# A change to a kernel

A Trainium2 kernel in Tile. Each change is traced through the code before it is run; then its result is given, and at the end why.

## The inputs

From the reference program:

~~~python
D_MODEL = 1024
BATCH = 1
SEQ = 256
DEPTH = 2
N_MIXERS = 2
N_POOL_GROUPS = 4
POOL_GROUP = D_MODEL // N_POOL_GROUPS
POOL_WINDOWS = (2, 4, 8, 16)
N_HEADS = 16
QK_NOPE = 64
QK_ROPE = 32
V_HEAD = 64
Q_LORA = D_MODEL // 4
KV_LORA = D_MODEL // 8
ROPE_THETA = 10000.0
D_FF = 11 * D_MODEL // 4
Q_BLOCK = 128
EPS = 1e-6
N_MOD = 9
N_POOL_LAYERS = (DEPTH + 1) // 2
N_MLA_LAYERS = DEPTH // 2
ATTN_SCALE = (QK_NOPE + QK_ROPE) ** -0.5
kernel_name = "hybrid_pool_mla_macaron_encoder"
_drawn_inputs = setup_inputs
def setup_inputs(seed: int = 0) -> dict:
    key = jax.random.key(seed)
    ks = jax.random.split(key, 20)
    n = jax.random.normal
    f32 = jnp.float32
    return {
        "x": n(ks[0], (BATCH, SEQ, D_MODEL), f32),
        "c": n(ks[1], (BATCH, D_MODEL), f32),
        "ada_w": n(ks[2], (DEPTH, D_MODEL, N_MOD * D_MODEL), f32) * (0.5 * D_MODEL ** -0.5),
        "ada_b": n(ks[3], (DEPTH, N_MOD * D_MODEL), f32) * 0.01,
        "norm_g": 1.0 + 0.05 * n(ks[4], (DEPTH, 6, D_MODEL), f32),
        "ffn_w_in": n(ks[5], (DEPTH, 2, D_MODEL, 2 * D_FF), f32) * D_MODEL ** -0.5,
        "ffn_w_out": n(ks[6], (DEPTH, 2, D_FF, D_MODEL), f32) * D_FF ** -0.5,
        "pool_w": n(ks[7], (N_POOL_LAYERS, N_POOL_GROUPS, POOL_GROUP, POOL_GROUP), f32) * POOL_GROUP ** -0.5,
        "pool_b": n(ks[8], (N_POOL_LAYERS, N_POOL_GROUPS, POOL_GROUP), f32) * 0.01,
        "pool_scale": 1.0 + 0.05 * n(ks[9], (N_POOL_LAYERS, D_MODEL), f32),
        "mla_w_in": n(ks[10], (N_MLA_LAYERS, D_MODEL, Q_LORA + KV_LORA + QK_ROPE), f32) * D_MODEL ** -0.5,
        "mla_q_norm": 1.0 + 0.05 * n(ks[11], (N_MLA_LAYERS, Q_LORA), f32),
        "mla_kv_norm": 1.0 + 0.05 * n(ks[12], (N_MLA_LAYERS, KV_LORA), f32),
        "mla_w_uq": n(ks[13], (N_MLA_LAYERS, Q_LORA, N_HEADS, QK_NOPE + QK_ROPE), f32) * Q_LORA ** -0.5,
        "mla_w_uk": n(ks[14], (N_MLA_LAYERS, KV_LORA, N_HEADS, QK_NOPE), f32) * KV_LORA ** -0.5,
        "mla_w_uv": n(ks[15], (N_MLA_LAYERS, KV_LORA, N_HEADS, V_HEAD), f32) * KV_LORA ** -0.5,
        "mla_w_o": n(ks[16], (N_MLA_LAYERS, N_HEADS * V_HEAD, D_MODEL), f32) * (N_HEADS * V_HEAD) ** -0.5,
    }
def setup_inputs(seed=0):
    import zlib
    import numpy as np
    out = dict(_drawn_inputs(seed))
    spreads = {}
    factors = {'pool_b': 4.215, 'mla_q_norm': 5.6}
    for name, (base, spread) in spreads.items():
        noise = np.random.default_rng([zlib.crc32(name.encode()), seed]).standard_normal(out[name].shape)
        drawn = base * np.exp(spread * noise) if base else spread * noise
        out[name] = __import__('jax').numpy.asarray(drawn.astype(out[name].dtype))
    for name, factor in factors.items():
        out[name] = (out[name] * factor).astype(out[name].dtype)
    return out
~~~

## The kernel

This version passes the check below. Parts that the changes do not touch are left out, as marked.

~~~python
import math
from contextlib import ExitStack
import numpy as np
import concourse.bass as bass
import concourse.tile as tile
from concourse import mybir
from concourse.masks import make_identity
from concourse._compat import with_exitstack
F32 = mybir.dt.float32
F32R = mybir.dt.float32r
AF = mybir.ActivationFunctionType
ALU = mybir.AluOpType
AX = mybir.AxisListType
P = 128
D = 1024
S = 256
NT = S // P
KD = D // P
# ... lines 19 to 56 left out
):
    nc = tc.nc
    PSUM = bass.MemoryType.PSUM
    cpool = ctx.enter_context(tc.tile_pool(name="const", bufs=1))
    hlp = ctx.enter_context(tc.tile_pool(name="hl", bufs=N_HL))
    rawp = ctx.enter_context(tc.tile_pool(name="raw", bufs=N_RAW))
    rowp = ctx.enter_context(tc.tile_pool(name="row", bufs=2))
    smallp = ctx.enter_context(tc.tile_pool(name="small", bufs=2))
    statp = ctx.enter_context(tc.tile_pool(name="stat", bufs=4))
    psum = ctx.enter_context(tc.tile_pool(name="psum", bufs=2, space=PSUM))
# ... lines 67 to 70 left out
    def tr_tile(name):
        return psum.tile([P, 512], F32, tag="tr", name=name)
    def acc_tile(t, name):
        return [psum.tile([P, 512], F32, tag=f"acc{t}{hf}", name=f"{name}_{hf}", bufs=1) for hf in range(2)]
    def hT_tile(t, part, name):
        return rowp.tile([P, KD, P], F32R, tag=f"hT{part}{t}", name=name, bufs=1)
# ... lines 77 to 80 left out
        nc.tensor.matmul(ps, lhsT=lh, rhs=rh, start=first, stop=False)
        nc.tensor.matmul(ps, lhsT=lh, rhs=rl, start=False, stop=False)
        nc.tensor.matmul(ps, lhsT=ll, rhs=rh, start=False, stop=last)
    def warm(n, tag, bufs):
        scratch = psum.tile([P, 512], F32, tag=tag, name="warm", bufs=bufs)
        def more(n):
            for _ in range(n):
                nc.tensor.matmul(scratch[:, 0:P], lhsT=ident, rhs=ident, start=True, stop=True)
        more(n)
        return more
    c_col = cpool.tile([P, KD], F32, name="c_col")
    nc.sync.dma_start(c_col, c_in.rearrange("o (p k) -> p (o k)", k=KD))
# ... lines 93 to 95 left out
    ident = cpool.tile([P, P], F32, name="ident")
    make_identity(nc, ident)
# ... lines 98 to 104 left out
    sc = cpool.tile([P, KD], F32, name="sc")
# ... lines 106 to 110 left out
    def load_columns(parts, base):
        rows = rowp.tile([P, 512], F32, tag="bc", name="rows", bufs=4)[:, :P]
        n = 0
        for ap in parts:
            r = ap.shape[0]
            nc.sync.dma_start(rows[n : n + r, :], ap)
            n += r
        def turn():
            ps = tr_tile("ps_cols")
            nc.tensor.transpose(ps[:, :n], rows[:n, :], ident[:n, :n])
# ... lines 121 to 133 left out
    class Bulk:
# ... lines 135 to 143 left out
        def index(self, key):
            return next((i for i, t in enumerate(self.tasks) if t[0] == key), -1)
# ... lines 146 to 216 left out
    def ada_vector(layer, m, finish, hold=None, prefetch=None):
        st = {}
        wv = ada_w[layer].rearrange("(p k) n -> p k n", k=KD)
# ... lines 220 to 233 left out
                    st["acc"] = rowp.tile([P, D], F32, tag="acc", name=f"aacc{layer}{m}", bufs=3)
# ... lines 235 to 244 left out
    def ada_half(layer, m, hf, accs, pieces=(1, 1)):
        st = {}
        wv = ada_w[layer].rearrange("(p k) n -> p k n", k=KD)
        c0 = m * D + hf * 512
        def load(q):
            def go():
                raw = raw_tile(f"adah{m}{hf}{q}")
                rv = raw.rearrange("p (k n) -> p k n", k=4)
                for k in range(0, 4, 4 // pieces[q]):
                    ks = slice(k, k + 4 // pieces[q])
# ... lines 255 to 261 left out
                    accs[m] = rowp.tile([P, D], F32, tag="acc", name=f"aacc{layer}{m}", bufs=3)
# ... lines 263 to 274 left out
    def finish_cols(layer, m, js=range(KD)):
        def go(acc, ps=None):
            ps = tr_tile(f"ps_mod{layer}{m}") if ps is None else ps
            j0, n = js[0], len(js)
            for j in js:
# ... lines 280 to 286 left out
            if (layer, m) not in mods:
                mods[layer, m] = cpool.tile([P, KD], F32, name=f"mod{layer}{m}")
            col = mods[layer, m][:, j0 : j0 + n]
            b = C_B + layer * 72 + m * KD + j0
            def after():
                nc.vector.tensor_add(col, ps[:, j0 : j0 + n], cols[:, b : b + n])
                if m % 3 == 1:
                    g = (layer * 6 + 2 * (m // 3)) * KD + j0
                    nc.vector.scalar_tensor_tensor(col, col, 1.0, cols[:, g : g + n], op0=ALU.add, op1=ALU.mult)
            return after
        return go
    def finish_turned(layer, m):
        def parts(acc):
            def part(hf):
                ps = tr_tile(f"ps_turn{layer}{m}{hf}")
                for j in range(4):
                    c0 = (hf * 4 + j) * P
                    nc.tensor.transpose(ps[:, j * P : (j + 1) * P], acc[:, c0 : c0 + P], ident)
                if hf == 0:
                    mods[layer, m] = cpool.tile([P, KD], F32, name=f"mod{layer}{m}")
                col = mods[layer, m]
                def after():
                    nc.vector.reduce_sum(col[:, hf * 4 : hf * 4 + 4], ps.rearrange("p (j q) -> p j q", j=4), axis=AX.X)
                    if hf == 1:
                        b = C_B + layer * 72 + m * KD
                        nc.vector.tensor_add(col, col, cols[:, b : b + KD])
                        if m % 3 == 1:
                            g = (layer * 6 + 2 * (m // 3)) * KD
                            nc.vector.scalar_tensor_tensor(
                                col, col, 1.0, cols[:, g : g + KD], op0=ALU.add, op1=ALU.mult
# ... lines 317 to 331 left out
    def gate(layer, sub, hold=None, in_parts=True):
        m = 3 * sub + 2
        rows = []
        def prefetch():
            for hf in range(2):
# ... lines 337 to 339 left out
                ):
                    r = rowp.tile([P, 512], F32, tag="bc", name="bc", bufs=4)
                    nc.sync.dma_start(r, ap.to_broadcast([P, 512]))
                    rows.append(r)
        def half(acc, dst, hf, ps, halves=None, staged=None):
            sl = slice(hf * 512, (hf + 1) * 512)
# ... lines 346 to 348 left out
            else:
                for i, part in enumerate(halves):
# ... lines 351 to 353 left out
            def after():
                nc.vector.tensor_add(dst[:, sl], ps if staged is None else dst[:, sl], rows[2 * hf])
                nc.vector.scalar_tensor_tensor(
                    dst[:, sl], dst[:, sl], 1.0, rows[2 * hf + 1], op0=ALU.add, op1=ALU.mult
# ... lines 358 to 362 left out
        def finish(acc, banks, staged=None):
# ... lines 364 to 383 left out
    def rstd(ss, k):
        ms = statp.tile([P, 1], F32, tag="ms", name="ms")
        nc.vector.scalar_tensor_tensor(ms, ss[:, 0:1], float(k * EPS), ss[:, 1:2], op0=ALU.add, op1=ALU.add)
        r = statp.tile([P, 1], F32, tag="r", name="r")
# ... lines 388 to 394 left out
    def post_sq(y, weight):
        ss = statp.tile([P, 2], F32, tag="ss", name="ss")
        for hf in range(2):
# ... lines 398 to 408 left out
    def post_add(t, y, norm, G, last=False):
        r, tmp, early = norm
        s2 = None if last else statp.tile([P, 2], F32, tag="ss", name="s2")
        for hf in range(2):
            sl = slice(hf * 512, (hf + 1) * 512)
# ... lines 414 to 432 left out
    def turn_half(t, hf, xr, ps=None):
        ps = tr_tile(f"ps_h{t}{hf}") if ps is None else ps
        for j in range(4):
            kk = hf * 4 + j
            nc.tensor.transpose(ps[:, j * P : (j + 1) * P], xr[:, kk * P : (kk + 1) * P], ident)
        return ps
    def mod_half(t, hf, ps, hT, layer, sub, on_act):
# ... lines 440 to 444 left out
        bsl = slice(hf * 4, hf * 4 + 4)
# ... lines 446 to 478 left out
    class FFN:
        def __init__(self, layer, fi):
            self.layer, self.fi = layer, fi
            self.wi, self.wo = {}, {}
# ... lines 483 to 504 left out
        def task_out(self, c):
            wo = ffn_w_out[self.layer, self.fi].rearrange("(a p) d -> p a d", p=P)
            st = []
            def load():
                raw = raw_tile(f"wo{c}")
                nc.sync.dma_start(raw.rearrange("p (a d) -> p a d", a=2), wo[:, 2 * c : 2 * c + 2, :])
                st.append(raw)
            def put(h, lo):
                self.wo[c] = (h.rearrange("p (a d) -> p a d", a=2), lo.rearrange("p (a d) -> p a d", a=2))
            return (("wo", self.layer, self.fi, c), load, *split_work(f"wo{c}", st, put))
        def plan(self, ada, first_chunk=0, extra_out=None, last=NCH - 1):
            ada = list(ada)
            slots = list(range(max(2, first_chunk - 1), last))
            per = {c: len(ada) * (i + 1) // len(slots) - len(ada) * i // len(slots) for i, c in enumerate(slots)}
# ... lines 519 to 538 left out
        def high_out(self, c):
            bulk.high(("wo", self.layer, self.fi, c))
        def need_out(self, c):
            bulk.until(("wo", self.layer, self.fi, c))
        def mm_in(self, ps, c, t, hT, ks):
            hh, hl = hT
            for k in ks:
                wh, wl = self.wi[c, k // 4]
                mm3(ps, hh[:, k, :], hl[:, k, :], wh[:, k % 4, :], wl[:, k % 4, :], k == 0, k == KD - 1)
# ... lines 548 to 553 left out
        def inn(self, c, t, hT, mid=nop):
            ps = psum.tile([P, 512], F32, tag="in", name=f"in{c}{t}")
            self.mm_in(ps, c, t, hT, range(4))
            mid()
            self.mm_in(ps, c, t, hT, range(4, KD))
            return ps
        def tr(self, c, t):
            g = self.st[c, t]
            ps = tr_tile(f"ps_g{c}{t}")
            for a in range(2):
                nc.tensor.transpose(ps[:, a * P : (a + 1) * P], g[:, a * P : (a + 1) * P], ident)
# ... lines 565 to 568 left out
        def outt(self, c, t, mid=nop):
# ... lines 570 to 573 left out
            wh, wl = self.wo[c]
            parts = [
                (lhs, rhs, a, hf, c == 0 and a == 0 and i == 0, c == NCH - 1 and a == 1 and i == 2)
                for a in range(2)
                for i, (lhs, rhs) in enumerate(((gh, wh), (gh, wl), (gl, wh)))
# ... lines 579 to 582 left out
            for i, (lhs, rhs, a, hf, f, l) in enumerate(parts):
                if i == 6:
                    mid()
                nc.tensor.matmul(
                    acc[hf], lhsT=lhs[:, a, :], rhs=rhs[:, a, hf * 512 : (hf + 1) * 512], start=f, stop=l
                )
        def head(self, hT0, chain1):
# ... lines 590 to 599 left out
            wo0 = ("wo", self.layer, self.fi, 0)
# ... lines 601 to 604 left out
            self.tr(0, 0)
# ... lines 606 to 609 left out
            ps = self.inn(0, 1, hT1, lambda: self.tr(1, 0))
            self.act(ps, 0, 1)
            self.outt(1, 0)
            self.tr(0, 1)
# ... lines 614 to 619 left out
        def head_first(self, hT, h0, halves):
            pss = {}
            for c in range(3):
                if c > 0:
                    a = acc_tile(c - 1, f"first{c}")
                for t in range(NT):
                    pss[c, t] = psum.tile([P, 512], F32, tag="in", name=f"in0{t}") if c == 0 else a[t]
# ... lines 627 to 634 left out
            def rest(c, t):
                if c == 0:
                    hh, hl = hT[t]
                    wh, wl = self.wi[0, 1]
                    for lh, w in ((hh, wh), (hl, wh), (hh, wl)):
                        for k in range(4, KD):
                            nc.tensor.matmul(
                                pss[c, t], lhsT=lh[:, k, :], rhs=w[:, k % 4, :], start=False,
                                stop=lh is hh and w is wl and k == KD - 1,
                            )
                else:
                    self.mm_in(pss[c, t], c, t, hT[t], range(4, KD))
# ... lines 647 to 654 left out
            self.tr(0, 0)
# ... lines 656 to 658 left out
            self.tr(0, 1)
            self.act(pss[1, 1], 1, 1)
            rest(2, 0)
            self.tr(1, 0)
# ... lines 663 to 665 left out
            self.tr(1, 1)
# ... lines 667 to 670 left out
            self.tr(2, 0)
# ... lines 672 to 675 left out
        def unit(self, c, t, hT):
# ... lines 677 to 685 left out
            self.tr(*self.pend_tr[0])
# ... lines 687 to 695 left out
        def tail(self, hT, post0, pre0, after, next_weights, nxt=None, between=nop, between2=(nop, nop), silu_done=nop):
# ... lines 697 to 704 left out
            self.tr(c10, 0)
# ... lines 706 to 710 left out
            self.tr(c9, 1)
# ... lines 712 to 720 left out
            def mid():
                self.tr(c10, 1)
# ... lines 723 to 730 left out
    def pool_task():
# ... lines 732 to 738 left out
        def put(h, lo):
            pool_st["w"] = (h.rearrange("p (k n) -> p k n", k=KD), lo.rearrange("p (k n) -> p k n", k=KD))
# ... lines 741 to 748 left out
    def pool_map(t, hT):
        hh, hl = hT
        wh, wl = pool_st["w"]
        z = pool_st["z"][:, t * D : (t + 1) * D]
        copies = []
        for hf in range(2):
            ps = psum.tile([P, 512], F32, tag="in", name=f"z{t}{hf}")
            for g in range(2):
                for a in range(2):
                    k = hf * 4 + g * 2 + a
                    mm3(
                        ps[:, g * GW : (g + 1) * GW], hh[:, k, :], hl[:, k, :], wh[:, k, :], wl[:, k, :],
                        a == 0, a == 1,
                    )
            sl = slice(hf * 512, (hf + 1) * 512)
# ... lines 764 to 766 left out
        acc = acc_tile(t, f"accp{t}")
        for hf in range(2):
# ... lines 769 to 776 left out
    def pool_mix(acc, t, tt, groups=range(NG)):
# ... lines 778 to 785 left out
    def pool_scale_rows(t, acc, halves=(0, 1)):
# ... lines 787 to 789 left out
        for hf in halves:
            sl = slice(hf * 512, (hf + 1) * 512)
            nc.vector.tensor_mul(y[:, sl], acc[hf], pool_st["bs"][:, D + hf * 512 : D + (hf + 1) * 512])
        return [y[:, 0:512], y[:, 512:1024]]
    mla = {}
    def mla_tasks():
# ... lines 796 to 804 left out
        for q in range(2):
            add(
# ... lines 807 to 811 left out
                lambda h, lo, q=q: mla.__setitem__(
# ... lines 813 to 822 left out
        add("mukv", fill_ukv, 2048, lambda h, lo: mla.__setitem__("ukv", (h, lo)))
        for q in range(2):
            add(
# ... lines 826 to 828 left out
                lambda h, lo, q=q: mla.__setitem__(("uq", q), (h, lo)),
            )
        wov = mla_w_o.rearrange("(j p) d -> p j d", p=P)
        for q in range(4):
            add(
# ... lines 834 to 838 left out
                lambda h, lo, q=q: mla.__setitem__(
                    ("wo", q), (h.rearrange("p (j d) -> p j d", j=2), lo.rearrange("p (j d) -> p j d", j=2))
                ),
            )
    def mla_consts():
        mla["ktab"] = cpool.tile([P, NT, 64], F32, name="ktabs")
        nc.sync.dma_start(mla["ktab"], ktab)
    def mla_query_consts():
        mla["qtab"] = [smallp.tile([P, S], F32, tag="sil", name=f"qtab{a}") for a in range(2)]
        for a in range(2):
            nc.sync.dma_start(mla["qtab"][a], qtab[:, a, :])
    def mla_latents(t, hT, mid=nop):
        hh, hl = hT
        ps = psum.tile([P, 512], F32, tag="in", name=f"lat{t}")
        for k in range(KD):
            if k == 4:
                mid()
            wh, wl = mla["win", k // 4]
            mm3(ps[:, :WIN_COLS], hh[:, k, :], hl[:, k, :], wh[:, k % 4, :], wl[:, k % 4, :], k == 0, k == KD - 1)
        return ps
    def mla_latents_sq(t, ps):
        junk = rowp.tile([P, 512], mybir.dt.bfloat16, tag="junk", name="junk", bufs=1)
        ss = statp.tile([P, 2], F32, tag="ss", name="ss")
# ... lines 862 to 864 left out
        kr = statp.tile([P, 64], F32, tag="kr", name="kr", bufs=2)
        nc.vector.tensor_mul(kr, ps[:, QL + KVL : WIN_COLS], mla["ktab"][:, t, :])
# ... lines 867 to 872 left out
    def mla_latents_norm(t, ps, ss, cn):
        ms = statp.tile([P, 2], F32, tag="ms2", name="ms2")
        nc.vector.tensor_scalar(ms, ss, EPS, None, op0=ALU.add)
        r = statp.tile([P, 2], F32, tag="r2", name="r2")
# ... lines 877 to 881 left out
    def mla_latT(t, cn):
        if t == 0:
            lats = [rowp.tile([P, D], F32R, tag="acc", name=f"latT{i}", bufs=3) for i in range(2)]
            mla["latT"] = lats
        lq, lk = mla["latT"]
        ts = slice(t * P, (t + 1) * P)
# ... lines 888 to 892 left out
        for j in (2, 3, 0, 1):
            nc.tensor.transpose(pt[:, j * P : (j + 1) * P], cn[:, j * P : (j + 1) * P], ident)
# ... lines 895 to 900 left out
        split(ckh[:, ts], ckl[:, ts], cs[:, 2 * P : 3 * P])
        split(krh[:, ts], krl[:, ts], pt[:, 3 * P :])
        split(cqh[:, :, ts], cql[:, :, ts], cs[:, : 2 * P].rearrange("p (k q) -> p k q", k=2))
        mla.update(cq=(cqh, cql), ck=(ckh, ckl), kr=(krh, krl))
    def mla_values(t):
        ckh, ckl = mla["ck"]
        uh, ul = mla["ukv"]
        ts = slice(t * P, (t + 1) * P)
        v = rowp.tile([P, D], F32, tag=f"hTH{t}", name=f"v{t}", bufs=1)
        mla["v", t] = v
        copies = []
        pss = acc_tile(1, f"v{t}")
        for hf in range(2):
            sl = slice(hf * 512, (hf + 1) * 512)
            wsl = slice(1024 + hf * 512, 1024 + (hf + 1) * 512)
            ps = pss[hf]
            mm3(ps, ckh[:, ts], ckl[:, ts], uh[:, wsl], ul[:, wsl], True, True)
# ... lines 918 to 920 left out
    def preload(func):
        t = statp.tile([P, 1], F32, tag="preload", name="preload")
        nc.scalar.activation(t, mhalf, func)
    def mla_heads(during_act, during):
        cqh, cql = mla["cq"]
        ckh, ckl = mla["ck"]
        uh, ul = mla["ukv"]
        kt = [
            rowp.tile([P, KD, P], F32R, tag=f"hTL{s}", name=f"kT{s}", bufs=1)
# ... lines 930 to 933 left out
        def rotary_keys(s):
            for x, kr_x in enumerate(mla["kr"]):
                nc.vector.tensor_copy(kt[s][64:128, 0, x, :], kr_x[64:128, :].bitcast(F32))
                nc.scalar.copy(kt[s][0:64, 1, x, :], kr_x[0:64, :].bitcast(F32))
        oTh = hl_tile("oTH").rearrange("p (j q) -> p j q", j=KD)
        oTl = hl_tile("oTL").rearrange("p (j q) -> p j q", j=KD)
        mla["o"] = (oTh, oTl)
# ... lines 941 to 947 left out
        def pe_k(h):
            pr = h // 2
            ps = tr_tile(f"ps_k{pr}")
            wsl = slice(pr * P, (pr + 1) * P)
            mm3(ps[:, :S], uh[:, wsl], ul[:, wsl], ckh, ckl, True, True)
            st["k", pr] = ps
        def k_high(h):
            pr, s = h // 2, (h // 2) % 2
            for o in range(2):
                b = slice(o * 64, o * 64 + 64)
                nc.scalar.copy(kt[s][b, o, 0, :], st["k", pr][b, :S])
        def k_low(h):
            pr, s = h // 2, (h // 2) % 2
            ps = st.pop(("k", pr))
            for o in range(2):
                b = slice(o * 64, o * 64 + 64)
                nc.vector.tensor_sub(kt[s][b, o, 1, :], ps[b, :S], kt[s][b, o, 0, :].bitcast(F32))
        def pe_q(h):
            ps = tr_tile(f"ps_q{h}")
            wsl = slice(h * P, (h + 1) * P)
            for k in range(2):
                wh, wl = mla["uq", k]
                mm3(ps[:, :S], wh[:, wsl], wl[:, wsl], cqh[:, k, :], cql[:, k, :], k == 0, k == 1)
            st["q", h] = ps
        def q_mod(h):
            qm = smallp.tile([P, S], F32, tag="g", name=f"qm{h}")
            nc.vector.tensor_mul(qm, st["q", h][:, :S], mla["qtab"][h % 2])
# ... lines 975 to 983 left out
        def pe_s(h):
            s = (h // 2) % 2
            qh, ql = st.pop(("q", h))
            ps = psum.tile([P, 512], F32, tag="in", name=f"s{h}")
            for t in range(NT):
                ts = slice(t * P, (t + 1) * P)
                mm3(
                    ps[:, t * S : (t + 1) * S], qh[:, ts], ql[:, ts], kt[s][:, h % 2, 0, :], kt[s][:, h % 2, 1, :],
                    True, True,
                )
            st["s", h] = ps
        def s_max(h):
            nm = statp.tile([P, 2], F32, tag="nm", name=f"nm{h}")
            nc.vector.reduce_max(nm, st["s", h].rearrange("p (t k) -> p t k", t=2), axis=AX.X, negate=True)
            st["nm", h] = nm
        def s_exp(h):
            ps, nm = st.pop(("s", h)), st.pop(("nm", h))
            p = rowp.tile([P, 512], F32, tag="hs", name=f"p{h}", bufs=4)
            sm = statp.tile([P, 2], F32, tag="sm", name=f"sm{h}")
            for t in range(NT):
                nc.scalar.activation(
                    p[:, t * S : (t + 1) * S], ps[:, t * S : (t + 1) * S], AF.Exp, bias=nm[:, t : t + 1],
                    accum_out=sm[:, t : t + 1],
                )
            st["p", h] = (p, sm)
        def p_norm(h):
            p, sm = st["p", h]
            rs = statp.tile([P, 2], F32, tag="rs", name=f"rs{h}")
            nc.vector.reciprocal(rs, sm)
            nc.gpsimd.tensor_scalar(p[:, 0:S], p[:, 0:S], rs[:, 0:1], None, op0=ALU.mult)
            nc.vector.tensor_scalar(p[:, S : 2 * S], p[:, S : 2 * S], rs[:, 1:2], None, op0=ALU.mult)
            st["p", h] = p
        def pe_pt(h):
            p = st.pop(("p", h))
            ps = att(0, h) if h < LATE else tr_tile(f"pt{h}")
            pv = ps.rearrange("p (k q) -> p k q", k=2)
            for kk in range(2):
                for t in range(NT):
                    nc.tensor.transpose(
                        pv[:, kk, t * P : (t + 1) * P], p[:, t * S + kk * P : t * S + (kk + 1) * P], ident
                    )
            st["pt", h] = ps
        def pt_copy(h):
            if h % 2 == 0:
                st["pT", h // 2] = rowp.tile([P, 2, 2, S], F32, tag="xr", name=f"pT{h // 2}")
            nc.scalar.copy(st["pT", h // 2][:, h % 2], st.pop(("pt", h)).rearrange("p (k q) -> p k q", k=2))
        def pe_pv(h):
            pr = h // 2
            pT = st.pop(("pT", pr))
            ps = (att(1, pr) if h < LATE + 1 else psum.tile([P, 512], F32, tag="in", name=f"pv{h}"))[:, 0:S]
            for kk in range(2):
                for o in range(2):
                    nc.tensor.matmul(
                        ps[o * 64 : o * 64 + 64, :],
                        lhsT=mla["v", kk][:, pr * P + o * 64 : pr * P + o * 64 + 64],
                        rhs=pT[:, o, kk, :],
                        start=kk == 0,
                        stop=kk == 1,
                    )
            st["o", pr] = ps
        def o_high(h):
            nc.scalar.copy(oTh[:, h // 2, :], st["o", h // 2])
        def o_low(h):
            nc.vector.tensor_sub(oTl[:, h // 2, :], st.pop(("o", h // 2)), oTh[:, h // 2, :].bitcast(F32))
        def on(i, lag, f):
            if 0 <= i - lag < HEADS:
                f(i - lag)
        even = lambda f: (lambda h: f(h) if h % 2 == 0 else None)
        odd = lambda f: (lambda h: f(h) if h % 2 == 1 else None)
        for i in range(HEADS + 7):
            on(i, 5, pt_copy)
            on(i, 6, odd(o_high))
            on(i, 2, pe_s)
            on(i, 0, even(pe_k))
            on(i, 0, pe_q)
            on(i, 2, s_max)
            on(i, 1, q_low)
            on(i, 3, p_norm)
            on(i, 0, even(k_high))
            on(i, 0, q_mod)
            on(i, 4, pe_pt)
            if i < 2:
                rotary_keys(i)
            during_act(i)
            on(i, 5, odd(pe_pv))
            on(i, 2, s_exp)
            on(i, 6, odd(o_low))
            during(i)
            on(i, 0, q_high)
            on(i, 0, even(k_low))
# ... lines 1074 to 1094 stand in the diff
    with_load = lambda t, f: (t[0], lambda: (t[1](), f()), *t[2:])
    first[1] = with_load(first[1], lambda: load_x(0))
    first[2] = with_load(first[2], lambda: load_x(1))
    h01, h11 = ada_half(0, 0, 1, accs), ada_half(0, 1, 1, accs, (1, 2))
    first += [f0.task_in_whole(0, 0), h01[0], f0.task_in(1, 0), h01[1], *h11, f0.task_in_whole(2, 0)]
    ss1 = shift_scale(0, 1)
    first += [f0.task_in(0, 1), ss1[0], f0.task_in(1, 1), ss1[1], f0.task_in(2, 1), f0.task_out(0)]
    first += [ss1[2], f0.task_out(1), ss1[3], f0.task_in(3, 0), f0.task_in(3, 1)]
    for t_ in first:
        bulk.add(*t_)
    ss2 = shift_scale(0, 2, (6, 7))
    f0.plan(ss1[4:] + gate(0, 0, in_parts=False) + ss2[:4] + gate(0, 1, hold="pool") + ss2[4:6], first_chunk=4, extra_out=2)
    pool_task()
    for t_ in ss2[6:]:
        bulk.add(*t_)
    f2.plan(gate(0, 2) + shift_scale(1, 0) + shift_scale(1, 1))
    f3.plan(gate(1, 0) + shift_scale(1, 2, (6, 7)) + gate(1, 1, hold="mla"))
    mla_tasks()
    f5.plan(gate(1, 2), last=NCH - 3)
    def first_rstd(t):
        s2 = statp.tile([P, 2], F32, tag="ss", name="s2")
        for hf in range(2):
            sumsq_half(s2, xt[t][:, hf * 512 : (hf + 1) * 512], hf, 1.0 / 32.0)
        return s2
    def chain1_of(y, weight, G, layer, sub, ss=None):
        def gen():
            r = post_norm(1, y, weight, G, ss=ss)
            yield
            s2 = post_add(1, y, r, G)
            yield
            xr = pre_xr(1, s2)
            yield
            yield pre(1, xr, layer, sub, banks=acc_tile(1, "ps_h1"))
        return gen
    def ffn(f, hT0, chain1, layer, sub, nlayer, nsub, next_weights, nxt=None, silu_done=nop):
        hT1 = f.head(hT0, chain1)
        f.body(2, [hT0, hT1])
        return ffn_tail(f, [hT0, hT1], layer, sub, nlayer, nsub, next_weights, nxt, silu_done=silu_done)
    def ffn_tail(f, hT, layer, sub, nlayer, nsub, next_weights, nxt=None, between=nop, between2=(nop, nop), silu_done=nop):
        G = lambda: mods[layer, 3 * sub + 2]
        return f.tail(
            hT,
            lambda acc: post(0, acc, 0.5, G()),
            lambda xr: pre(0, xr, nlayer, nsub),
            lambda s2: pre_xr(0, s2),
            next_weights,
            nxt,
            between,
            between2,
            silu_done,
        )
    bulk.until(("adah", 0, 0, 1))
    turn_g()
    turn_b()
    bulk.finish_pe()
    s20 = first_rstd(0)
    xr0 = pre_xr(0, s20)
    bulk.until(("adah", 1, 0, 0))
    bulk.finish()
    s21 = first_rstd(1)
    xr1 = pre_xr(1, s21)
    hT = [new_hT(0), new_hT(1)]
    turned = [turn_half(0, 0, xr0)]
    warm(6, "acc11", 1)
    turned += [turn_half(1, 0, xr1, psum.tile([P, 512], F32, tag="acc10", name="ps_h10", bufs=1))]
    warm(4, "acc11", 1)
    bulk.until(("adah", 1, 0, 1))
    bulk.finish()
    parts = [mod_half(t, 0, ps, hT[t], 0, 0, t == 1) for t, ps in enumerate(turned)]
    def first_halves():
        bulk.until(("adah", 0, 1, 0))
        yield
        for high, low, _ in parts:
            high()
            low()
        bulk.until(("wi", 0, 0, 1, 0))
        yield
        bulk.until(("adah", 0, 1, 1))
        bulk.finish()
        late = [turn_half(0, 1, xr0)]
# ... lines 1175 to 1180 left out
        late = [mod_half(t, 1, ps, hT[t], 0, 0, t == 0) for t, ps in enumerate(late)]
# ... lines 1182 to 1211 left out
    rows_of_gate = held["pool"]([psum.tile([P, 512], F32, tag="in", name=f"ps_row{hf}") for hf in range(2)])
# ... lines 1213 to 1232 left out
    more = warm(0, "in", 2)
    after = [reduce_held(0, 6)]
# ... lines 1235 to 1238 left out
    r = post_norm(0, y0, 1.0, mods[0, 5], (0,))
    s2 = post_add(0, y0, r, mods[0, 5])
    y1 = pool_scale_rows(1, accp1, (0,))
    xr = pre_xr(0, s2)
    pool_scale_rows(1, accp1, (1,))
    ss = post_sq(y1, 1.0)
    for f in after:
        f()
    hT0 = pre(0, xr, 0, 2)
    more(6)
    def next_f3():
        f3.need_in(0, 1)
    hT0 = ffn(f2, hT0, chain1_of(y1, 1.0, mods[0, 5], 0, 2, ss), 0, 2, 1, 0, next_f3, ("wi", 1, 0, 1, 0))
    def next_mla():
        bulk.until(("mwi1",))
        mla_consts()
    hT0 = ffn(f3, hT0, chain1_of(f2.acc[1], 0.5, mods[0, 8], 1, 0), 1, 0, 1, 1, next_mla, silu_done=lambda: preload(AF.Exp))
    acc1 = f3.acc[1]
    lat0 = mla_latents(0, hT0)
    after = [reduce_held(1, 7, psum.tile([P, 512], F32, tag="acc00", name="ps_mod17", bufs=1))]
    mla_query_consts()
    r = post_norm(1, acc1, 0.5, mods[1, 2])
    bulk.high(("mukv",))
    s2 = post_add(1, acc1, r, mods[1, 2])
    bulk.low_part(("mukv",), 1024, 2048, False)
    xr = pre_xr(1, s2)
    ss0, cn0 = mla_latents_sq(0, lat0)
    scale0 = mla_latents_norm(0, lat0, ss0, cn0)
    hT1 = pre(1, xr, 1, 1)
    bulk.high_part(("muq0",), 0, 1024)
    scale0()
    bulk.low_part(("muq0",), 0, 1024, False)
    bulk.high_part(("muq1",), 0, 1024)
    bulk.high_part(("muq0",), 1024, 2048)
    def latents_ready():
        mla_latT(0, cn0)
        bulk.high_part(("muq1",), 1024, 2048)
        bulk.low_part(("mukv",), 0, 1024, True)
    after += [reduce_held(1, 6, psum.tile([P, 512], F32, tag="acc01", name="ps_mod16", bufs=1))]
    for f in after:
        f()
    warm(2, "acc10", 1)
    lat1 = mla_latents(1, hT1, latents_ready)
    copies = mla_values(0)
    stage = []
    rows_of_gate = held["mla"](acc_tile(0, "gate_rows"), stage)
    more = warm(0, "in", 2)
    ss1, cn1 = mla_latents_sq(1, lat1)
    scale1 = mla_latents_norm(1, lat1, ss1, cn1)
    for f in copies:
        f()
    scale1()
    for f in stage:
        f()
    bulk.low_part(("muq1",), 0, 1024, False)
    mla_latT(1, cn1)
    more(4)
    out_acc = {}
    def during_act(i):
        if 6 <= i < 14:
            n, piece = divmod(i - 6, 4)
            bulk.high_part((f"mwo{n}",), piece * 512, piece * 512 + 512)
    def during(i):
        if i == 1:
            out_acc["v"] = mla_values(1)
        elif i == 2:
            for f in out_acc.pop("v"):
                f()
        elif i in (4, 5):
            bulk.low_part((f"muq{i - 4}",), 1024, 2048, True)
        elif 7 <= i < 15:
            m, last = divmod(i - 7, 4)
            bulk.low_part((f"mwo{m}",), last * 512, last * 512 + 512, last == 3, nc.gpsimd)
        elif i == HEADS + 2:
            out_acc[0] = acc_tile(0, "accm0")
            mla_out(0, out_acc[0], range(0, 4))
            bulk.until(("mwo2",))
            rows_of_gate([0])
        elif i == HEADS + 3:
            bulk.until(("mwo3",))
            rows_of_gate([1])
            f5.high_in(0, 0)
        elif i == HEADS + 5:
            mla_out(0, out_acc[0], range(4, 7))
            preload(AF.Silu)
    mla_heads(during_act, during)
    acc0 = out_acc[0]
    mla_out(0, acc0, range(7, 8))
    f5.need_in(0, 0)
    r = post_norm(0, acc0, 1.0, mods[1, 5])
    s2 = post_add(0, acc0, r, mods[1, 5])
    acc1 = acc_tile(1, "accm1")
    mla_out(1, acc1, range(0, 6))
    f5.high_in(0, 1)
    xr = pre_xr(0, s2)
    f5.need_in(0, 1)
    f5.high_in(1, 0)
    hT0 = pre(0, xr, 1, 2)
    mla_out(1, acc1, range(6, 8))
    hT1 = f5.head(hT0, chain1_of(acc1, 1.0, mods[1, 5], 1, 2))
    f5.body(2, [hT0, hT1])
    f5.tail([hT0, hT1], lambda acc: post(0, acc, 0.5, mods[1, 8], True), nop, nop, nop)
    post(1, f5.acc[1], 0.5, mods[1, 8], True)
def _shape_constants():
    f = np.float32
    t = np.arange(S)
    mix = np.zeros((S, NG, S), f)
    for g, w in enumerate((2, 4, 8, 16)):
        hi = np.clip(t + w // 2, 0, S)
        lo = np.clip(t - w // 2, 0, S)
        inside = (t[:, None] >= lo[None, :]) & (t[:, None] < hi[None, :])
        mix[:, g, :] = inside / (hi - lo)[None, :].astype(f) - np.eye(S, dtype=f)
    inv = (1.0 / (10000.0 ** (np.arange(0, 32, 2, dtype=f) / f(32)))).astype(f)
    ang = np.arange(S, dtype=f)[:, None] * inv[None, :]
    cos, sin = np.cos(ang).astype(f), np.sin(ang).astype(f)
    ktab = np.concatenate([cos, cos, -sin, sin], axis=1).reshape(NT, P, 64).transpose(1, 0, 2)
    rope = np.concatenate([cos, cos, -sin, sin], axis=1).T
    one = np.ones((64, S), f)
    scale = f(96.0**-0.5)
    qtab = np.stack([np.concatenate([one, rope]), np.concatenate([rope, one])], axis=1) * scale
    return (
        np.ascontiguousarray(mix.reshape(S, NG * S)),
        np.ascontiguousarray(qtab.astype(f)),
        np.ascontiguousarray(ktab),
    )
_INS = [
    "x", "c", "ada_w", "ada_b", "norm_g", "ffn_w_in", "ffn_w_out", "pool_w", "pool_b", "pool_scale",
    "mla_w_in", "mla_q_norm", "mla_kv_norm", "mla_w_uq", "mla_w_uk", "mla_w_uv", "mla_w_o",
    "mix", "qtab", "ktab",
]
def kernel(**inputs):
    import concourse.bacc as _bacc
    import concourse.tile as _tile
    from concourse.bass_utils import run_bass_kernel_spmd as _run
    host = {k: np.asarray(v) for k, v in inputs.items()}
    host["mix"], host["qtab"], host["ktab"] = _shape_constants()
    wi = host["mla_w_in"][0]
    host["mla_w_in"] = np.concatenate([wi, wi[:, 400:416], wi[:, 384:400]], axis=1)
    uq = host["mla_w_uq"][0]
    nope, rope = uq[:, :, :64], np.concatenate([uq[:, :, 64:], uq[:, :, 80:], uq[:, :, 64:80]], axis=2)
    even = np.concatenate([nope, rope], axis=2)
    odd = np.concatenate([rope, nope], axis=2)
    even[:, 1::2] = odd[:, 1::2]
    host["mla_w_uq"] = even.reshape(QL, HEADS * P)
    host["mla_w_uk"] = host["mla_w_uk"][0].reshape(KVL, D)
    host["mla_w_uv"] = host["mla_w_uv"][0].reshape(KVL, D)
    host["mla_w_o"] = host["mla_w_o"][0]
    nc = _bacc.Bacc("TRN2", target_bir_lowering=False, num_devices=1)
    arrays, args = {}, []
    for name in _INS:
        a = np.ascontiguousarray(host[name])
        arrays[f"in_{name}_dram"] = a
        args.append(
            nc.dram_tensor(f"in_{name}_dram", a.shape, mybir.dt.from_np(a.dtype), kind="ExternalInput").ap()
        )
    args.append(nc.dram_tensor("out_0_dram", (1, S, D), F32, kind="ExternalOutput").ap())
    with _tile.TileContext(nc) as tc, tc.manual_schedule():
        kernel_body(tc, *args)
    r = _run(nc, [arrays], core_ids=[0])
    return r.results[0]["out_0_dram"]
~~~

## The check

Each version is built for the chip and then run in the instruction-level simulator with its race detector on. The run must end, and the outputs must be finite and agree with the reference within bounds. A version can fail by a data race, a semaphore race, a deadlock, NaN or inf, wrong values, a read of memory that it has not written, or a refusal by the build. The simulator fills memory that was never written with NaN and refuses most reads of bytes that still belong to an earlier tile. Tile gives a tile its slot at its first write; tiles of one tag take their slots in the order in which the code first writes them, while other ready work may be reordered; a deadlock over slots is found when the kernel is built. The race detector takes semaphore waits and drains, with what follows from them, as order. Queue order serves between TensorE's matmuls and transposes, except in the row-tile case below; on another engine it does not order a compute instruction's write after an earlier compute instruction's read, whatever the distance. It also counts as data races, when nothing orders them, two engines on one PSUM bank and 32-partition quadrant, reads included; two matmuls from different row tiles of one tiling mode into one bank and quadrant; and two Pool instructions in which different Q7 cores both read or both write the same 16 partitions, the cores being counted from each operand's start partition. A wait on an engine's compute instruction covers its earlier compute instructions. Most reads of SBUF or PSUM bytes last written under another tensor's name are refused, padding included.

## Change 1, to the kernel above

~~~diff
--- before.py
+++ after.py
@@ -1071,24 +1071,30 @@
             during(i)
             on(i, 0, q_high)
             on(i, 0, even(k_low))
+    def fence():
+        ps = psum.tile([P, 512], F32, tag="tr", name="fence")
+        col = statp.tile([P, 1], F32, tag="r", name="fence_col")
+        nc.tensor.matmul(ps[:, 0:P], lhsT=ident, rhs=ident, start=True, stop=True)
+        nc.vector.tensor_copy(col, ps[:, 0:1])
+        nc.tensor.matmul(ps[0:1, 0:P], lhsT=col, rhs=ident, start=True, stop=True)
     def mla_out(t, acc, js):
         oTh, oTl = mla["o"]
         ts = slice(t * P, (t + 1) * P)
-        for j in js:
-            wh, wl = mla["wo", j // 2]
-            for lhs, rhs, f, l in (
-                (oTh, wh, j == 0, False),
-                (oTh, wl, False, False),
-                (oTl, wh, False, j == KD - 1),
-            ):
-                for hf in range(2):
-                    nc.tensor.matmul(
-                        acc[hf],
-                        lhsT=lhs[:, j, ts],
-                        rhs=rhs[:, j % 2, hf * 512 : (hf + 1) * 512],
-                        start=f,
-                        stop=l,
-                    )
+        for flip in range(2):
+            fence()
+            for j in js:
+                wh, wl = mla["wo", j // 2]
+                for i, (lhs, rhs) in enumerate(((oTh, wh), (oTh, wl), (oTl, wh))):
+                    for o in range(2):
+                        hf = o ^ flip
+                        rows = slice(o * 64, o * 64 + 64)
+                        nc.tensor.matmul(
+                            acc[hf],
+                            lhsT=lhs[rows, j, ts],
+                            rhs=rhs[rows, j % 2, hf * 512 : (hf + 1) * 512],
+                            start=j == 0 and i == 0 and flip == 0,
+                            stop=j == KD - 1 and i == 2 and flip == 1,
+                        )
     f0, f2, f3, f5 = FFN(0, 0), FFN(0, 1), FFN(1, 0), FFN(1, 1)
     accs = {}
     first = ada_half(0, 0, 0, accs) + ada_half(0, 1, 0, accs, (1, 2))
@@ -1319,11 +1325,10 @@
             rows_of_gate([1])
             f5.high_in(0, 0)
         elif i == HEADS + 5:
-            mla_out(0, out_acc[0], range(4, 7))
             preload(AF.Silu)
     mla_heads(during_act, during)
     acc0 = out_acc[0]
-    mla_out(0, acc0, range(7, 8))
+    mla_out(0, acc0, range(4, 8))
     f5.need_in(0, 0)
     r = post_norm(0, acc0, 1.0, mods[1, 5])
     s2 = post_add(0, acc0, r, mods[1, 5])
~~~

### Trace

1. Diff hunks, in order.
 - New `fence()`: a PSUM tile of tag "tr" (2 slots), a [P,1] F32 tile of tag "r" in `statp` (4 slots), a matmul, a VectorE copy, and a second matmul.
 - `mla_out`: each 128-row contraction becomes two 64-row ones. `flip` swaps which row half feeds which bank, with a `fence()` before each flip. Banks touched are `acc[0]` and `acc[1]`; the start and stop conditions are rewritten.
 - `during` at HEADS+5: `mla_out(0, ..., range(4, 7))` is removed.
 - After `mla_heads`: `range(7, 8)` becomes `range(4, 8)`.

2. `fence` operands. `lhsT=ident, rhs=ident` are F32 SBUF, written by `make_identity`, and the output `ps[:, 0:P]` is 128 fp32 columns, inside one bank. `nc.vector.tensor_copy(col, ps[:, 0:1])` reads column 0, which that matmul just wrote on all 128 partitions. The second matmul has `lhsT=col` [128,1] and `rhs=ident` [128,128], so its output is [1,128], matching `ps[0:1, 0:P]`. Both operands are F32. Every byte read was written under its own name one line earlier. All values are 0 or 1, so no NaN can arise. The last write of `ps` has no reader, which harms nothing.

3. Row-tile operands. `lhs[rows, j, ts]` takes partitions 0–63 or 64–127, 128 columns; `rhs[rows, j % 2, hf*512:...]` takes the same partitions, 512 columns. Start partitions agree at 0 or 64, which the Trainium skill's TensorE page allows for a row tile position (0/32/64/96). The output is 128 partitions × 512 fp32, one bank starting at partition 0. The dtypes are those of the full-height matmul that was replaced. The Trainium skill states no bar on float32r for a row tile; that leaves a small doubt, not a finding.

4. Are the sums complete? For a given j and i, flip 0 gives o=0 → `hf = 0` with rows 0–63, and o=1 → `hf = 1` with rows 64–127. Flip 1 gives o=0 → `hf = 1` with rows 0–63, and o=1 → `hf = 0` with rows 64–127. Each bank therefore gets both halves of each of the three products exactly once. Only the addition order changes.

5. Start flags. `start=j == 0 and i == 0 and flip == 0` is true at o=0 for `acc[0]` and at o=1 for `acc[1]`: once per bank, and on that bank's first matmul. At flip 1, j=0, it is false, so the partial sum survives. On the second call, `range(4, 8)` or `range(6, 8)`, j is never 0. The PSUM page says a `first_mm` clears the whole bank over the written quadrants; M=128 covers all four and each group has its bank to itself. The stop is true only at j=7, i=2, flip 1, once for each bank. The flags count out correctly.

6. Do two row tiles meet in one bank and quadrant? Within flip 0, j=0: (rows 0, bank 0), (rows 64, bank 1), repeated three times; j=3 is the same. A bank sees a single row tile throughout a flip. In flip 1 the pairing is reversed, so bank 0 passes from row tile 0 to row tile 64. Queue order does not serve across row tiles, so this crossing needs a wait. It also occurs between calls: call one ends with rows 64 → bank 0, and call two starts with rows 0 → bank 0.

7. Does `fence()` supply that wait? Its first matmul is queued behind all of flip 0's. The VectorE copy reads `ps`, so it waits on that matmul, and a wait on an engine's compute instruction covers its earlier compute instructions, including every flip 0 matmul. The second fence matmul reads `col`, freshly written by that copy, so TensorE needs a wait on a VectorE tick it cannot yet have observed. Flip 1's matmuls stand behind it on the queue, hence after the wait. The chain PE → DVE → PE is real. The fence sits inside `for flip in range(2)`, ahead of both flips, so the call-to-call crossing is covered too.

8. Could flip 1's matmuls be placed ahead of the fence, since no data links them? `with ..., tc.manual_schedule()` wraps the body, and the listing interleaves engines by hand throughout. The printed code indicates written order on TensorE. This remains the riskiest point.

9. Tag "tr" slots at HEADS+2 = 18. Printed order: `pt_copy(13)`, `p_norm(15)`, `pe_pt(14)`, `pe_pv(13)`, then `during(18)`. `pt14`, where h >= LATE puts it in "tr", is live until `pt_copy(14)` at i=19. The other slot is free once `pt_copy(13)`, already written, has run. The first fence takes it; the second needs a slot while `pt14` still holds its own. Slots come from a free pool, so it reuses the first fence's slot after that fence's last matmul, which waits only on a VectorE copy. No cycle appears. LATE's value is left out, but it can only lower the pressure. After the heads, `range(4, 8)` finds every `pt_copy` already written.

10. Later fences. `mla_out(1, acc1, range(0, 6))` follows `post_add(0, ...)`; `range(6, 8)` follows `pre(0, xr, 1, 2)`, whose "tr" readers are called before it. Tag "r" has 4 slots, and `post_norm`'s `r` has its readers in `post_add`, written ahead of the next fence. `col` frees after the second fence matmul. Ahead of a fence, VectorE holds no printed work that waits on matmuls after it. Deadlock is not found.

11. Bank sharing between engines. The fence's bank is first written by TensorE, read by VectorE, then written again behind the `col` wait, so reads and writes alternate with waits. A reused slot, say after the ScalarE read of `pt13`, passes by tile release. `accm0`'s earlier users (`gate_rows` among them) release by the same route. `acc0` is read by `post_norm` after the last flip, through a dependence on that tile.

12. The moved range. At i=18, `range(0, 4)` needs pairs 0–3 and `mwo0`, `mwo1`; `low_part` for m=0,1 ended at i=14, and `o_low(7)` ran at i=13. `range(4, 8)` needs `mwo2` and `mwo3`, awaited at i=18 and i=19, and pair 7, whose `o_high(15)` and `o_low(15)` run at i=21. All precede the call. The removed line took no wait of its own with it; `preload(AF.Silu)` stays.

13. Weighing. No certain fault was met. The riskiest new access is flip 1's write of bank 0 from rows 64–127 after flip 0's from rows 0–63. It is closed by `nc.tensor.matmul(ps[0:1, 0:P], lhsT=col, ...)`, which waits on VectorE. Residual doubts are scheduler order, the "tr" slots at i=18, and row-tiled float32r at the build. The forecast is a pass.

Verdict before the run: it passes the check (chance of passing: 77 in 100).

### Result

The version passed the check. It also gave the right result on a Trainium2 chip.

## Why change 1 passed

A near version failed with a data race:

~~~text
PsumBankConflict: PSUM bank conflict (core 0): PE WRITE(accm0_1_6004) and the earlier PE WRITE(accm0_1_6004) both use PSUM bank 7, partitions 0-31, and nothing orders them: the earlier instruction is PE instruction #3163 and engine PE is only synchronized with PE instructions through #3131. PSUM collision: two Tensor Engine matmuls from different row tiles (stationary operands at SBUF partitions 64 and 0, tiling mode 64x128) write the same PSUM bank quadrant (partitions 0-127 and 0-127) without ordering. The PE array runs different row tiles of one tiling mode concurrently; on trn2 this is NRT error 1004 (PSUM_COLLISION) at 4 or more fp32 columns per matmul and silently wrong sums at 1-2 col [cut]
~~~

From that version to this one:

~~~diff
--- before.py
+++ after.py
@@ -1072,10 +1072,15 @@
             on(i, 0, q_high)
             on(i, 0, even(k_low))
+    def fence():
+        ps = psum.tile([P, 512], F32, tag="tr", name="fence")
+        col = statp.tile([P, 1], F32, tag="r", name="fence_col")
+        nc.tensor.matmul(ps[:, 0:P], lhsT=ident, rhs=ident, start=True, stop=True)
+        nc.vector.tensor_copy(col, ps[:, 0:1])
+        nc.tensor.matmul(ps[0:1, 0:P], lhsT=col, rhs=ident, start=True, stop=True)
     def mla_out(t, acc, js):
         oTh, oTl = mla["o"]
         ts = slice(t * P, (t + 1) * P)
         for flip in range(2):
-            if flip:
-                warm(1, "in", 2)
+            fence()
             for j in js:
                 wh, wl = mla["wo", j // 2]
@@ -1321,9 +1326,8 @@
             f5.high_in(0, 0)
         elif i == HEADS + 5:
-            mla_out(0, out_acc[0], range(4, 7))
             preload(AF.Silu)
     mla_heads(during_act, during)
     acc0 = out_acc[0]
-    mla_out(0, acc0, range(7, 8))
+    mla_out(0, acc0, range(4, 8))
     f5.need_in(0, 0)
     r = post_norm(0, acc0, 1.0, mods[1, 5])
~~~

`mla_out` now feeds each bank from two row tiles: flip 0 sends rows 64 to 127 to `acc[1]`, and flip 1 sends rows 0 to 63 there. The message and the PSUM page give the rule: matmuls of different row tiles of one tiling mode may not write one bank and quadrant unordered. The check text adds that queue order does not serve across row tiles.

The near version had only `warm(1, "in", 2)` before flip 1 and nothing before flip 0. `warm` issues TensorE matmuls on `ident`; it may wait for the earlier readers of its slot, but on no other engine's result that depends on flip 0's matmuls. Its run reported two writes of `accm0_1`, stationary partitions 64 and 0, with PE synchronized only through #3131 and the earlier write at #3163. That is likely the flip 0 to flip 1 crossing.

`fence()` closes both crossings. `nc.vector.tensor_copy(col, ps[:, 0:1])` waits on the first fence matmul, which is queued behind every earlier `mla_out` matmul, and a wait covers earlier instructions of that engine. `lhsT=col` then makes TensorE wait on VectorE. The fence stands before each flip, so calls are separated as well. The old code used full-height operands, so it had no row-tile crossing.

The trace in hindsight. The forecast was right. Steps 6 and 7 decided it: they found the crossings between flips and between calls, and followed the PE, VectorE, PE chain.

Step 2 is false in "Every byte read was written under its own name one line earlier": that holds for `ps` and `col`, but `ident` is read too and was written much earlier, by `make_identity`, as the step itself says.

Step 8 rested on a guess about written order. Steps 9 to 11 leaned partly on left-out lines: `LATE`, `att`, `pre` and `post_norm`.

The pass settles for this build the scheduler order, the "tr" slots at i=18 and the acceptance of the row-tiled matmuls. The chip result settles that this version computes correctly there; no chip result of the near version is shown.

To carry over. When a matmul is split by contraction rows and a PSUM bank and quadrant pass from one row tile to another of one tiling mode, check at every crossing, between calls too, that TensorE has an explicit drain or a wait that covers the earlier matmuls, such as one on another engine's result that depends on them or on a later TensorE matmul; more TensorE matmuls in between are neither.
